# Seven-stage transformer stack: feed-forward, attention and mLSTM mixer, sparse attention, convolution

A Trainium2 kernel in Tile, and a series of changes to it. Each change is traced through the code, then its result is given.

The kernel keeps a 512 by 1024 activation transposed in eight `X` tiles and runs the stages of `STAGES` over it in order. Weights stream by DMA into a `raw` ring and are split into high and low F32R parts, so that `mm3` forms each product from three TensorE matmuls into PSUM. ScalarE and VectorE evacuate PSUM into tiles of the `big` pool, which has one slot per tag, and GpSimd takes part of the elementwise work. Generators in `side_work` and `slow_work` and functions in `deferred` interleave slower work with the projections. The framework derives every semaphore from the recorded tile accesses, and a tile takes its slot at its first write, after the earlier tile of that slot is released.

## The inputs

The reference program's inputs, by name, type and shape:

~~~text
x: float32 [1, 512, 1024]
ffn1_pre_g: float32 [1, 1024]
ffn1_w_gate: float32 [1, 1024, 2816]
ffn1_w_up: float32 [1, 1024, 2816]
ffn1_w_down: float32 [1, 2816, 1024]
ffn1_post_g: float32 [1, 1024]
mix_pre_g: float32 [1, 1024]
w_in: float32 [1, 1024, 10760]
conv_w: float32 [1, 4, 2048]
conv_b: float32 [1, 2048]
mlstm_i_bias: float32 [1, 4]
mlstm_f_bias: float32 [1, 4]
mlstm_head_g: float32 [1, 1024]
w_att_branch: float32 [1, 512, 1024]
w_mlstm_branch: float32 [1, 1024, 1024]
w_out: float32 [1, 1024, 1024]
mix_post_g: float32 [1, 1024]
ffn2_pre_g: float32 [1, 1024]
ffn2_w_gate: float32 [1, 1024, 2816]
ffn2_w_up: float32 [1, 1024, 2816]
ffn2_w_down: float32 [1, 2816, 1024]
ffn2_post_g: float32 [1, 1024]
c_2: float32 [1, 1024]
positions_2: int32 [1, 512]
ada_w_2: float32 [2, 1024, 6144]
ada_b_2: float32 [2, 6144]
norm1_g_2: float32 [2, 1024]
norm2_g_2: float32 [2, 1024]
attn_w_in_2: float32 [1, 1024, 2120]
attn_q_norm_g_2: float32 [1, 64]
attn_k_norm_g_2: float32 [1, 64]
idx_k_ln_g_2: float32 [1, 64]
idx_k_ln_b_2: float32 [1, 64]
attn_w_out_2: float32 [1, 1024, 1024]
conv_w_in_2: float32 [1, 1024, 3072]
conv_w_2: float32 [1, 3, 1024]
conv_w_out_2: float32 [1, 1024, 1024]
ffn_w_gate_2: float32 [2, 1024, 2816]
ffn_w_up_2: float32 [2, 1024, 2816]
ffn_w_down_2: float32 [2, 2816, 1024]
~~~

## The kernel

This version passes the check below. Parts that the changes do not touch are left out, as marked.

~~~python
import math
from contextlib import ExitStack
import numpy as np
import concourse.bass as bass
import concourse.tile as tile
from concourse import mybir
from concourse._compat import with_exitstack
F32 = mybir.dt.float32
F32R = mybir.dt.float32r
BF = mybir.dt.bfloat16
I32 = mybir.dt.int32
AF = mybir.ActivationFunctionType
ALU = mybir.AluOpType
AX = mybir.AxisListType
P = 128
S = 512
D = 1024
ND = D // P
NT = S // P
DFF = 2816
EPS = 1e-6
NEG = -1e30
STAGES = ("ffn1", "mix", "ffn2", "dsa", "ffn3", "conv", "ffn4")
MIX_COLS = {}
# ... lines 25 to 29 left out
DSA_COLS = {"q": 0, "k": 1024, "v": 1280, "qi": 1536, "ki": 2048, "wi": 2112}
C_ID, C_INV, C_PERM, C_ZSEL, C_EXP, C_MASK, C_ROPC, C_ROPS, C_END = (
    0, 128, 130, 258, 458, 714, 1866, 2378, 2890)
C_KEEP = C_PERM
# ... lines 34 to 60 left out
class Weights:
    NRAW, NHL = 3, 4
# ... lines 63 to 74 left out
    def load(self, n):
        for _ in range(n):
            self._load()
    def _load(self):
        src, kt, cols = self.chunks[self.n_load]
        t = self.rp.tile([P, kt, cols], F32, tag="raw", name=f"raw{self.n_load}")
        self.nc.sync.dma_start(t, src)
        self.raw[self.n_load] = t
        self.n_load += 1
    def _loads(self):
        whole = self.units[max(self.n_split - 1, 0)][1]
        while self.n_load < min(len(self.chunks), whole + self.NRAW):
            self._load()
    def pump(self, most=None):
        nc = self.nc
        todo = len(self.units) if most is None else most
        while self.n_split < min(len(self.units), self.n_done + 2 * self.NHL) and todo:
# ... lines 92 to 99 left out
            hi, lo = (p.tile(shape, F32R, tag=t, name=f"{t}{self.n_split}") for p, t in pools)
# ... lines 101 to 114 left out
    def done(self):
        self.n_ring -= not self.units[self.n_done][3]
        self.n_done += 1
        self.pump()
def chunk(w, k0, kt, c0, cols):
    return w[k0 * P:(k0 + kt) * P, c0:c0 + cols].rearrange("(k p) c -> p k c", p=P), kt, cols
def chunk_T(key, w, k0, kt, c0, cols):
    return key, [chunk(w, k0, kt, c0, cols)], [(0, (0, kt, c, min(c + P, cols)), False) for c in range(0, cols, P)]
def chunk_N(key, w, k0, kt, c0, cols):
    return key, [chunk(w, k0, kt, c0, cols)], [(0, (k, k + 2, 0, cols), False) for k in range(0, kt, 2)]
HALVES = ((0, 12), (12, 10))
def plan_out(key, w):
    plan = [chunk_T(key, w, 0, ND, c, 256) for c in range(0, D - 256, 256)]
    subs = [(0, (0, ND, 0, P), False)] + [(0, (k, k + ND // 2, P, 2 * P), True) for k in (0, ND // 2)]
    return plan + [(key, [chunk(w, 0, ND, D - 256, 256)], subs)]
def plan_ffn(n, wg, wu, wd, aside=True, first=False):
    plan = []
    for t0, nt in HALVES:
# ... lines 133 to 145 left out
def plan_mix(A):
    w = A["w_in"][0]
    C = MIX_COLS
# ... lines 149 to 155 left out
    def qk(n):
        return [chunk_T("mix", w, 0, ND, C["qk"] + o + 256 * n, 256) for o in (0, 1024)]
# ... lines 158 to 170 left out
def plan_dsa(A):
    w = A["attn_w_in_2"][0]
    C = DSA_COLS
# ... lines 174 to 187 left out
def body(ctx: ExitStack, tc: tile.TileContext, A: dict, consts: bass.AP, out: bass.AP,
# ... lines 189 to 192 left out
    cp = ctx.enter_context(tc.tile_pool(name="cst", bufs=1))
    bp = ctx.enter_context(tc.tile_pool(name="big", bufs=1))
    rawp = ctx.enter_context(tc.tile_pool(name="raw", bufs=Weights.NRAW))
    hlp = ctx.enter_context(tc.tile_pool(name="hl", bufs=Weights.NHL))
    tp = ctx.enter_context(tc.tile_pool(name="tmp", bufs=4))
    sp = ctx.enter_context(tc.tile_pool(name="side", bufs=2))
    sp1 = ctx.enter_context(tc.tile_pool(name="side1", bufs=2))
    cl = ctx.enter_context(tc.tile_pool(name="col", bufs=8))
    pmm = ctx.enter_context(tc.tile_pool(name="pmm", bufs=4, space=bass.MemoryType.PSUM))
    pbg = ctx.enter_context(tc.tile_pool(name="pbg", bufs=1, space=bass.MemoryType.PSUM))
    uniq = [0]
    def nm(s):
        uniq[0] += 1
        return f"{s}_{uniq[0]}"
    def big(tag, dt=F32, shape=(P, S)):
        return bp.tile(list(shape), dt, tag=tag, name=nm(tag))
    def tmp(shape=(P, S), dt=F32):
        return tp.tile(list(shape), dt, tag="t", name=nm("t"))
    def side(tag, shape, dt=F32):
        return sp.tile(list(shape), dt, tag=tag, name=nm(tag))
    def colt(shape=(P, 4)):
        return cl.tile(list(shape), F32, tag="col", name=nm("col"))
    def pm():
        return pmm.tile([P, S], F32, tag="mm", name=nm("mm"))
    def pb(tag):
        return pbg.tile([P, 1024], F32, tag=tag, name=nm(tag))
# ... lines 219 to 233 left out
    W = Weights(nc, rawp, hlp, (((sp, "ada_w"), (sp, "ada_w")), ((sp1, "wide"), (sp1, "wide"))), plan)
    pre = {"ffn1": "ffn1_pre_g", "mix": "mix_pre_g", "ffn2": "ffn2_pre_g"}
    cst = cp.tile([P, C_KEEP], F32, tag="cst", name="cst")
# ... lines 237 to 248 left out
    dram = ctx.enter_context(tc.tile_pool(name="dram", bufs=1, space=bass.MemoryType.DRAM))
    inv_col, sgn_col = cst[:, C_INV:C_INV + 1], cst[:, C_INV + 1:C_INV + 2]
    ones = cp.tile([P, P], F32, tag="ones", name="ones")
    nc.vector.memset(ones, 1.0)
    mhalf = cp.tile([P, 4], F32, tag="mhalf", name="mhalf")
    nc.vector.memset(mhalf, -0.5)
    masks = cp.tile([P, 1152], BF, tag="masks", name="masks")
# ... lines 256 to 274 left out
    gb = cp.tile([P, 1], F32, tag="gb", name="gb")
# ... lines 276 to 278 left out
    cA = cp.tile([P, P], F32, tag="cA", name="cA")
    cB = cp.tile([P, 76], F32, tag="cB", name="cB")
    g_cols = cp.tile([P, ND], F32, tag="g_cols", name="g_cols")
# ... lines 282 to 284 left out
    def gcol(n, d, n_cols=1):
        c = colA[n] + d
        return cA[:, c:c + n_cols]
    half_post = {}
    X = [big(f"X{d}") for d in range(ND)]
    table = [None]
    def act(o, i, f, **kw):
        want = "nle" if f in (AF.Exp, AF.Ln) else "silu" if f == AF.Silu else "sig" if f == AF.Sigmoid else "sin" if f == AF.Sin else None
        if want is not None and want != table[0]:
            if want == "nle":
                nc.scalar.preload_act_table_set("natural_log_exp_and_others")
            table[0] = want
        nc.scalar.activation(o, i, f, **kw)
    csilu = cp.tile([P, ND], F32, tag="csilu", name="csilu")
    def parameters():
        for rows, cols in ((rowsA, cA), (rowsB, cB)):
            ps = pb("B")
            nc.tensor.transpose(ps[:, :P], rows, ident)
            nc.vector.tensor_copy(cols, ps[:, :cols.shape[1]])
        for n in ("ffn1_post_g", "ffn2_post_g"):
            half_post[n] = cp.tile([P, ND], F32, tag="h" + n, name="h" + n)
            nc.vector.tensor_scalar(half_post[n], gcol(n, 0, ND), 0.5, None, op0=ALU.mult)
        act(csilu, cB[:, 64:72], AF.Silu)
        nc.gpsimd.dma_start(masks, consts[:, C_MASK:C_MASK + 1152])
        yield
    class Sums:
        def __init__(self, idle=False):
            self.acc = self.r = None
            self.idle = pm() if idle else None
            self.n = [0, 0]
            self.rest = {}
            self.work = {}
# ... lines 317 to 327 left out
        def add(self, t, final, eng=None, h=None, sq=None):
# ... lines 329 to 334 left out
            elif sq is not self.acc:
                (eng or nc.vector).tensor_tensor(self.acc[:, c], self.acc[:, c], sq[:, c], op=ALU.add)
        def to_columns(self, ps, todo, start=True):
            for i, (j, t, stop) in enumerate(todo):
                nc.tensor.matmul(ps[:, P * j:P * (j + 1)], t[:, P * j:P * (j + 1)], ones, start=start and i == 0,
                                 stop=stop, skip_group_check=True)
        def gather(self, h=None):
            blocks = range(NT) if h is None else range(2 * h, 2 * h + 2)
            rest = {j: self.rest.get(j // 2, self.rest.get(None)) for j in blocks}
            todo = [(j, self.acc, rest[j] is None) for j in blocks]
            todo += [(j, rest[j], True) for j in blocks if rest[j] is not None]
            if self.idle and h == 0:
                ps = self.idle
# ... lines 348 to 350 left out
            v, y = colt(), colt()
            c = slice(blocks[0], blocks[-1] + 1)
            nc.vector.tensor_scalar(v[:, c], ps[:, P * blocks[0]:P * blocks[-1] + 1:P], 1.0 / D, EPS,
                                    op0=ALU.mult, op1=ALU.add)
            nc.gpsimd.tensor_tensor(y[:, c], v[:, c], mhalf[:, c], op=ALU.pow)
            self.work[h] = ps, blocks, c, v, y
        def root(self, h=None):
            _, _, c, v, y = self.work[h]
            z = colt()
            self.r = self.r or colt()
            nc.vector.tensor_tensor(z[:, c], y[:, c], y[:, c], op=ALU.mult)
            nc.vector.scalar_tensor_tensor(z[:, c], v[:, c], -0.5, z[:, c], op0=ALU.mult, op1=ALU.mult)
            nc.vector.scalar_tensor_tensor(self.r[:, c], z[:, c], 1.5, y[:, c], op0=ALU.add, op1=ALU.mult)
        def spread(self, h=None):
            ps, blocks = self.work[h][:2]
            if ps is self.idle:
                ps = pb("A")
            for j in blocks:
                nc.tensor.matmul(ps[:, S + P * j:S + P * (j + 1)], self.r[:, j:j + 1].to_broadcast([P, P]),
                                 ident, start=True, stop=True)
            return ps[:, S:2 * S]
    def cols_of(h):
        return slice(0, S) if h is None else slice(256 * h, 256 * h + 256)
    def mm3(ps, whi, wlo, hhi, hlo, start, stop):
        nc.tensor.matmul(ps, whi, hhi, start=start, stop=False)
        nc.tensor.matmul(ps, whi, hlo, start=False, stop=False)
        nc.tensor.matmul(ps, wlo, hhi, start=False, stop=stop)
    side_work = []
    slow_work = []
# ... lines 380 to 390 left out
    def slow_step():
        if slow_work:
            try:
                next(slow_work[0])
            except StopIteration:
                slow_work.pop(0)
    def finish_side():
        while side_work or deferred:
            step()
# ... lines 400 to 409 left out
    def follow(*then):
        for f in then:
            if callable(f):
                f()
    beside = []
    opening = []
    def proj_T(key, n, rhs, evac, group=0, m=P, late=None, got=None, end=None):
        K = len(rhs)
# ... lines 418 to 421 left out
            def products(c, ks, h):
                (hi, lo), ps, t = parts[c], pss[c], cols_of(h)
                for k in ks:
                    mm3(ps[:hi.shape[2], t], hi[:, k, :], lo[:, k, :], rhs[k][0][:, t], rhs[k][1][:, t],
                        k == 0, k == K - 1)
# ... lines 427 to 469 left out
                def products(ps, ks, h):
                    t = cols_of(h)
                    for k in ks:
                        (hi, lo), kk = two[k // (K // 2)], k % (K // 2)
                        mm3(ps[:, t], hi[:, kk, :], lo[:, kk, :], rhs[k][0][:, t], rhs[k][1][:, t], k == 0, k == K - 1)
# ... lines 475 to 502 left out
        def second():
            for _ in half_maker(sums, make, 1, Rs):
                pass
# ... lines 506 to 513 left out
    def half_maker(sums, make, h, Rs):
        R = sums.spread(h)
# ... lines 516 to 549 left out
    def split(hi, lo, src):
        nc.scalar.copy(hi, src)
        nc.vector.tensor_tensor(lo, src, hi.bitcast(F32), op=ALU.subtract)
    def h_tiles():
        return [(big(f"H{d}", F32R), big(f"L{d}", F32R)) for d in range(ND)]
    xs = [Sums()]
    def x_square(d, h=None, idle=False):
        if d == 0 and not h and any(xs[0].n):
            xs[0] = Sums(idle)
        return xs[0].square(X[d], h)
    def x_done(d, h=None, soon=True, sq=None):
        sq = sq or x_square(d, h)
        xs[0].add(X[d], d == ND - 1 and (soon or h == 1), nc.gpsimd if d < 7 or h is not None else nc.vector, h, sq)
    def gain_only(n, first=False):
        H = h_tiles()
        def make(d, h=None):
            hi, lo = H[d]
            g, t = g_cols[:, d:d + 1] if first else gcol(n, d), cols_of(h)
            nc.scalar.activation(hi[:, t], X[d][:, t], AF.Copy, scale=g)
            return lambda: nc.vector.scalar_tensor_tensor(lo[:, t], X[d][:, t], g, hi.bitcast(F32)[:, t],
                                                          op0=ALU.mult, op1=ALU.subtract)
        return H, make
    def to_sbuf(ps, tag):
        t = big(tag)
        nc.scalar.copy(t, ps)
        return t
    left_over = []
    def times_norm(out, a, d, t, R, Rs):
        if d % 2:
            nc.gpsimd.tensor_tensor(out, a, Rs[:, t], op=ALU.mult)
        else:
            nc.vector.tensor_tensor(out, a, R[:, t], op=ALU.mult)
    def normed(gains, shift):
        H = h_tiles()
# ... lines 584 to 595 left out
    def ffn(key, H, late, down, end, closing=None):
        R = None
        def got(ps):
            nonlocal R
            R = to_sbuf(ps, "R")
# ... lines 601 to 621 left out
            def products(ps, parts, ks, h=None):
                t = cols_of(h)
                for k in ks:
                    (hi, lo), kk = parts[k // kh], k % kh
                    mm3(ps[:, t], hi[:, kk, :], lo[:, kk, :], acts[k][0][:, t], acts[k][1][:, t], k == 0, k == nt - 1)
# ... lines 627 to 688 left out
        def go_on():
            next(second)
        left_over.extend([go_on] * 4 + [lambda: (next(second), next(second, None))])
    def ffn_block1(n, H, following):
        F = [None] * ND
# ... lines 694 to 702 left out
        def closing():
            while slow_work:
                slow_step()
                yield
            if not following and "dsa" in stages:
                yield from modulation_end()
# ... lines 709 to 713 left out
    arow = cp.tile([P, P], F32, tag="arow", name="arow")
    brow = []
    modc = cp.tile([P, 96], F32, tag="modc", name="modc")
    gsc = cp.tile([P, 4, ND], F32, tag="gsc", name="gsc")
    def modulation(layers=(0, 1)):
        todo = [(layer, cg, k) for layer in layers for cg in range(8) for k in range(ND)]
        loaded = {}
        def load(i):
            if i < len(todo):
                layer, cg, k = todo[i]
                loaded[i] = side("ada_w", (P, 768))
                nc.gpsimd.dma_start(loaded[i], A["ada_w_2"][layer, k * P:(k + 1) * P, 768 * cg:768 * (cg + 1)])
# ... lines 726 to 736 left out
        for i, (layer, cg, k) in enumerate(todo):
            load(i + 1)
            w = loaded.pop(i)
            if k == 0:
                acc = sp1.tile([P, 768], F32, tag="wide", name=nm("wide"))
# ... lines 742 to 767 left out
    def mod(layer, what, d):
        c = 48 * layer + 8 * what + d
        return modc[:, c:c + 1]
    def ada_norm(layer, i):
        return normed(lambda d: gsc[:, 2 * layer + i, d:d + 1], lambda d: mod(layer, 3 * i, d))
    def gated(layer, i):
        def add(d, ps, h=None):
            t = cols_of(h)
            nc.vector.scalar_tensor_tensor(X[d][:, t], ps[:, t], mod(layer, 3 * i + 2, d), X[d][:, t],
                                           op0=ALU.mult, op1=ALU.add)
        return add
    final_stage = stages[-1]
    leaving, ripe = [], []
    def leave():
        if ripe:
            give(*ripe.pop(0))
        ripe.extend(leaving)
        leaving.clear()
    def give(d, h=None):
        ps = pb("B" if h != 1 else "A")
        js = range(NT) if h is None else range(2 * h, 2 * h + 2)
        for j in js:
            nc.tensor.transpose(ps[:, P * j:P * (j + 1)], X[d][:, P * j:P * (j + 1)], ident)
        o = tmp((P, NT, P))[:, js[0]:js[-1] + 1]
        nc.scalar.copy(o, ps[:, P * js[0]:P * (js[-1] + 1)])
        nc.sync.dma_start(out[0, P * js[0]:P * (js[-1] + 1), P * d:P * (d + 1)].rearrange("(j p) c -> p j c", p=P), o)
    def ffn_block2(key, layer, is_last):
        H = ada_norm(layer, 1)
# ... lines 796 to 806 left out
    def conv_block(layer):
        H = ada_norm(layer, 0)
        add = gated(layer, 0)
        Z = [(big(f"U{2 * i}", F32R), big(f"U{2 * i + 1}", F32R)) for i in range(ND)]
        hold = {}
        def evac(c, ps):
            dp, what, i = c // 6, (c % 6) // 2, c % 2
            d = 2 * dp + i
            if what == 0:
                hold[i] = tmp()
                nc.scalar.copy(hold[i], ps)
            elif what == 1:
                t = hold[i]
# ... lines 820 to 832 left out
        def evac_out(d, ps, h=None):
            add(d, ps, h)
            return lambda: x_done(d, h)
        proj_T("conv", ND, Z, evac_out, end=lambda: xs[0])
    def rstd_wide(out, v, t, scale, bias):
        act(t, v, AF.Ln, scale=scale, bias=bias)
        act(out, t, AF.Exp, scale=-0.5)
    def mixer(H, following):
        xsum = xs[0]
        keep = dram.tile([ND, P, S], F32, name="keep_x")
        ropc, rops = big("rc"), big("rs")
        nc.scalar.dma_start(ropc[0:32, :], consts[0:32, C_ROPC:C_ROPC + S])
        nc.scalar.dma_start(rops[0:32, :], consts[0:32, C_ROPS:C_ROPS + S])
        acol = cp.tile([P, NT, 4], F32, tag="acol", name="acol")
        gates_out = {}
        def gate_rows():
            z = gates[32:36]
            t1, t2 = side("sq", (P, S)), side("sq", (P, S))
            e, u = t1[32:36], t2[32:36]
            t3 = side("acc", (P, S))
            l = t3[32:36]
            nc.scalar.activation(u, z, AF.Abs)
            act(e, u, AF.Exp, scale=-1.0)
            nc.vector.tensor_scalar(u, e, 1.0, None, op0=ALU.add)
            act(l, u, AF.Ln)
            nc.vector.scalar_tensor_tensor(e, u, 1.0, e, op0=ALU.subtract, op1=ALU.subtract)
            yield
            nc.vector.reciprocal(u, u)
            nc.vector.tensor_tensor(e, e, u, op=ALU.mult)
            nc.vector.tensor_tensor(l, l, e, op=ALU.subtract)
            lf = t2[0:4]
            nc.vector.scalar_tensor_tensor(u, z, 0.0, l, op0=ALU.min, op1=ALU.subtract)
            nc.vector.tensor_copy(lf, u)
            yield
            one = t3[0:4]
            nc.vector.memset(one, 1.0)
            Fr, a = t1[0:4], gates[0:4]
            nc.vector.tensor_tensor_scan(Fr, one, lf, 0.0, op0=ALU.mult, op1=ALU.add)
            nc.vector.tensor_tensor(a, a, Fr, op=ALU.subtract)
            M = t2[0:4]
            nc.vector.tensor_tensor_scan(M, one, a, 0.0, op0=ALU.mult, op1=ALU.max)
            yield
            gio = gates_out["t"] = big("rc")
            nc.vector.tensor_scalar(gio[0:4], M, -1.0, None, op0=ALU.mult)
            nc.vector.tensor_tensor(Fr, Fr, M, op=ALU.add)
            act(Fr, Fr, AF.Exp, scale=-1.0)
            nc.vector.tensor_copy(gio[32:36], Fr)
            ps = pb("A")
            for j in range(NT):
                nc.tensor.transpose(ps[:, 4 * j:4 * j + 4], a[:, P * j:P * (j + 1)], ident[0:4, 0:4])
            nc.vector.tensor_copy(acol, ps[:, 0:16].rearrange("p (j h) -> p j h", h=4))
            yield
        va = {}
        R = None
        rcol = cp.tile([P, 2, 4], F32, tag="rcol", name="rcol")
        def norms(ps):
            nonlocal R
            R = to_sbuf(ps, "R")
            for d in range(ND):
                nc.sync.dma_start(keep[d], X[d])
            nc.vector.tensor_copy(rcol[:, 0], xsum.r)
            ps = pb("B")
            for r in range(4):
                nc.tensor.transpose(ps[:, P * r:P * (r + 1)], R[:, r:S:4], ident)
            nc.vector.tensor_copy(rcol[:, 1], ps[:, 0:S:P])
        wg_raw = tmp((P, ND, 8))
        nc.scalar.dma_start(wg_raw, A["w_in"][0][:, MIX_COLS["i"]:MIX_COLS["i"] + 8].rearrange("(k p) c -> p k c", p=P))
        att = [(big(f"F{2 * i}", F32R), big(f"F{2 * i + 1}", F32R)) for i in range(4)]
        QK = {}
        def att_heads(hh):
            q, k = QK[hh][:3], QK[hh][3:]
            vc = slice(P * hh, P * (hh + 1))
            sc = P ** -0.5
            def scores(r):
                ps = pb("A")
                rs = slice(P * r, P * (r + 1))
                nc.tensor.matmul(ps[:, 0:512], q[0][:, rs], k[0], start=True, stop=True)
                nc.tensor.matmul(ps[:, 512:640], q[1][:, rs], k[1][:, rs], start=True, stop=True)
                nc.tensor.matmul(ps[:, 640:768], q[2][:, rs], k[2][:, rs], start=True, stop=True)
                pr = side("ada_w", (P, 768))
                m0, m, l = colt((P, 1)), colt((P, 1)), colt((P, 1))
# ... lines 914 to 919 left out
                nc.vector.reciprocal(l, l)
                nc.gpsimd.tensor_scalar(pr, pr, l, 0.0, op0=ALU.mult, op1=ALU.add)
                return pr
            def transposed(pr):
                ps = pb("B")
                for b in range(6):
                    nc.tensor.transpose(ps[:, P * b:P * (b + 1)], pr[:, P * b:P * (b + 1)], ident)
                pt = sp1.tile([P, 768], F32, tag="wide", name=nm("wide"))
                nc.scalar.copy(pt, ps[:, 0:768])
                return ps[:, 768:896], pt
            def values(r, ps, pt):
# ... lines 931 to 933 left out
                hi, lo = att[hh]
                nc.scalar.copy(hi[:, r:S:4], ps)
                nc.vector.tensor_tensor(lo[:, r:S:4], ps, hi.bitcast(F32)[:, r:S:4], op=ALU.subtract)
            last = None
# ... lines 938 to 969 left out
        for hh in range(4):
            base = 6 * (hh % 2)
            QK[hh] = [big(f"U{base + i}") for i in range(6)]
            def evac(c, ps, hh=hh):
# ... lines 974 to 981 left out
                nc.vector.stream_shuffle(t2[0:32], x1, [(i + 16) % 32 for i in range(32)])
                nc.gpsimd.tensor_tensor(t1[0:32], x1, ropc[0:32], op=ALU.mult)
                nc.gpsimd.tensor_tensor(t2[0:32], t2[0:32], rops[0:32], op=ALU.mult)
                sums_of_two.append(lambda: nc.vector.tensor_tensor(x1, t1[0:32], t2[0:32], op=ALU.add))
                if hh:
# ... lines 987 to 996 left out
        def evac_ga(d, ps):
            part[d] = big(f"X{d}")
            nc.vector.tensor_tensor(part[d], ps, R, op=ALU.mult)
        proj_T("mix", ND, H, evac_ga)
        def att_gates():
            for d in range(ND):
                act(part[d], part[d], AF.Sigmoid)
                if d % 2:
                    yield
        side_work.append(att_gates())
        qk = {}
        def qk_tile(n, i, is_k):
            o = 4 * n + i + 2 * is_k
            return big(f"U{o}" if o < 12 else f"U{o + 8}")
# ... lines 1011 to 1022 left out
                qk[n, is_k, i] = y
            return evac
        vm = {}
        ml_raw = {}
        W.pool_lo = True
        proj_T("mix", 4, H, evac_qk(0))
        def mlstm_head(n):
            q = [qk[n, 0, 0], qk[n, 0, 1]]
            k = [qk[n, 1, 0], qk[n, 1, 1]]
            sel = ident[0:4, n:n + 1].to_broadcast([4, P])
            sel2 = ident[32:36, 32 + n:33 + n].to_broadcast([4, P])
            gio = gates_out["t"]
            ps = pb("A")
            nc.tensor.matmul(ps[:, 0:S], sel, gio[0:4], start=True, stop=True)
            nc.tensor.matmul(ps[:, S:2 * S], sel2, gio[32:36], start=True, stop=True)
            E0, E1 = side("ada_w", (P, 768)), side("ada_w", (P, 768))
            em = side("sq", (P, S))
            where = [(E0, 0), (E1, 0), (E0, 512), (E1, 384)]
            for j in range(NT):
                t, o = where[j]
                act(t[:, o:o + S - P * j], ps[:, P * j:S], AF.Exp, bias=acol[:, j, n:n + 1])
                nc.gpsimd.affine_select(t[:, o:o + P], t[:, o:o + P], pattern=[[1, P]], base=0,
                                        channel_multiplier=-1, compare_op=ALU.is_ge, fill=0.0)
            nc.scalar.copy(em, ps[:, S:2 * S])
            yield
            for i in range(2):
# ... lines 1049 to 1053 left out
            def score(ps, o, j):
                for i in range(2):
                    nc.tensor.matmul(ps[:, o:o + S - P * j], k[i][:, P * j:P * (j + 1)], q[i][:, P * j:],
                                     start=(i == 0), stop=(i == 1))
            def weigh(t, ps):
                nc.vector.scalar_tensor_tensor(t, ps, 1.0 / 16.0, t, op0=ALU.mult, op1=ALU.mult)
# ... lines 1060 to 1072 left out
            for i in range(2):
                c0 = 256 * (n % 2) + P * i
                for j in range(NT):
                    t, o = where[j]
                    nc.tensor.matmul(num[:, S * i + P * j:S * (i + 1)], vm[n // 2, j][:, c0:c0 + P],
                                     t[:, o:o + S - P * j], start=(j == 0), stop=(j == NT - 1))
            for j in range(NT):
                t, o = where[j]
                nc.tensor.matmul(den[:, P * j:], ones, t[:, o:o + S - P * j], start=(j == 0), stop=(j == NT - 1))
            ab = side("sq", (P, S))
            nc.scalar.activation(ab, den, AF.Abs)
# ... lines 1084 to 1087 left out
            for i, s in enumerate((s0, s1)):
                nc.scalar.copy(raw[i], num[:, S * i:S * (i + 1)])
                nc.scalar.activation(s, num[:, S * i:S * (i + 1)], AF.Square)
            nc.vector.tensor_tensor(s0, s0, s1, op=ALU.add)
            yield
            ps = pb("A")
            nc.tensor.matmul(ps[:, 0:S], ones, s0, start=True, stop=True)
            nc.vector.tensor_tensor(em, em, ps[:, 0:S], op=ALU.add)
            act(s1, em, AF.Ln, scale=1.0 / 256.0)
# ... lines 1097 to 1106 left out
        for g in range(2):
            for j in range(NT):
                vm[g, j] = big(f"U{12 + 4 * g + j}")
            proj_N("mix", ND, lambda k, j: (H[k][0][:, P * j:P * (j + 1)], H[k][1][:, P * j:P * (j + 1)]),
# ... lines 1111 to 1117 left out
        def sig(c, ps):
            s = gated_by[c] = tmp()
            nc.vector.tensor_tensor(s, ps, R, op=ALU.mult)
            act(s, s, AF.Sigmoid)
        proj_T("mix", ND, att, lambda d, ps: nc.vector.tensor_tensor(part[d], part[d], ps, op=ALU.mult))
        ML = [None] * ND
# ... lines 1124 to 1132 left out
            def tag(j, is_k):
                o = 4 * n + j + 2 * is_k
                return f"U{o}" if o < 12 else f"U{o + 8}"
# ... lines 1136 to 1159 left out
        F = [None] * ND
        sums = Sums()
        def evac_out(d, ps, h=None):
            t = cols_of(h)
            if not h:
                F[d] = big(f"F{d}")
            nc.scalar.copy(F[d][:, t], ps[:, t])
            return lambda: sums.add(F[d], d == ND - 1, nc.gpsimd if d < 7 else nc.vector, h)
        proj_T("mix", ND, merged, evac_out, group=4, end=lambda: sums)
        H, make = gain_only(following) if following else (None, None)
# ... lines 1170 to 1172 left out
    def angles():
        pos = big("F0", I32)
        nc.gpsimd.dma_start(pos, A["positions_2"].to_broadcast([P, S]))
        ang, k = big("F1"), big("F2")
        nc.vector.tensor_copy(ang, pos)
        nc.vector.tensor_scalar(ang, ang, inv_col, None, op0=ALU.mult)
        cos, sin = big("rc"), big("rs")
        magic = 12582912.0
        two_pi = 2.0 * math.pi
# ... lines 1182 to 1203 left out
    def newton(y, v, scale, t):
        nc.vector.tensor_tensor(t, y, y, op=ALU.mult)
        nc.vector.scalar_tensor_tensor(t, v, -0.5 * scale, t, op0=ALU.mult, op1=ALU.mult)
        nc.vector.scalar_tensor_tensor(y, t, 1.5, y, op0=ALU.add, op1=ALU.mult)
    def dsa_block(layer):
        some = sp1.tile([P, 768], F32, tag="wide", name="dsa_consts")
        nc.scalar.dma_start(some[:, 0:C_MASK - C_ZSEL], consts[:, C_ZSEL:C_MASK])
        H = ada_norm(layer, 0)
        cos, sin = trig["cos"], trig["sin"]
        wscale = 8.0 ** -0.5 * 64.0 ** -0.5
        def rope(out, raw, n=P, then=None):
            t = tmp()[0:n]
            for a in range(0, n, 64):
                nc.sync.dma_start(t[a:a + 32], raw[a + 32:a + 64])
                nc.sync.dma_start(t[a + 32:a + 64], raw[a:a + 32])
            nc.gpsimd.tensor_tensor(out, raw, cos[0:n], op=ALU.mult)
            def rest():
                nc.gpsimd.tensor_tensor(t, t, sin[0:n], op=ALU.mult)
                def last():
                    nc.vector.tensor_tensor(out, out, t, op=ALU.add)
                    if then:
                        then()
                deferred.append(last)
            deferred.append(rest)
        QI = [big(f"U{i}") for i in range(4)]
        HALF = [slice(64 * i, 64 * i + 64) for i in range(2)]
        ki = big("U4")
        KD = [big(f"U{6 + g}") for g in range(4)]
        def evac_qi(c, ps):
            raw = tmp()
            nc.scalar.copy(raw, ps)
            rope(QI[c], raw)
        ready = []
        wcol = cp.tile([P, P], F32, tag="arow", name="wcol")[:, 0:8 * NT].rearrange("p (j h) -> p j h", h=8)
        def evac_ki(c, ps):
            raw = big("F4")
            nc.scalar.copy(raw[0:72], ps[0:72])
            x = raw[0:64]
            def rest():
                both = pb("A")
                pw, p1 = both[:, 0:S], both[:, S:2 * S]
                for j in range(NT):
                    nc.tensor.transpose(pw[:, 72 * j:72 * (j + 1)], raw[0:72, P * j:P * (j + 1)], ident[0:72, 0:72])
                nc.tensor.matmul(p1[0:64], ones[0:64, 0:64], x, start=True, stop=True)
                nc.vector.scalar_tensor_tensor(x, p1[0:64], -1.0 / 64, x, op0=ALU.mult, op1=ALU.add)
                nc.vector.tensor_scalar(wcol, pw[:, 0:288].rearrange("p (j c) -> p j c", c=72)[:, :, 64:72],
                                        wscale, None, op0=ALU.mult)
                v, y = side("sq", (P, S))[0:64], side("sq", (P, S))[0:64]
                nc.scalar.activation(v, x, AF.Square)
                def more():
                    p2 = pb("A")[:, 0:S]
                    nc.tensor.matmul(p2[0:64], ones[0:64, 0:64], v, start=True, stop=True)
                    nc.vector.tensor_scalar(v, p2[0:64], 1.0 / 64, EPS, op0=ALU.mult, op1=ALU.add)
                    act(y, v, AF.Ln)
                    act(y, y, AF.Exp, scale=-0.5)
                    newton(y, v, 1.0, side("acc", (P, S))[0:64])
                    nc.vector.tensor_tensor(x, x, y, op=ALU.mult)
                    z = tmp()[0:64]
                    nc.vector.tensor_scalar(z, x, cB[0:64, 74:75], cB[0:64, 75:76], op0=ALU.mult, op1=ALU.add)
                    def last():
                        for i in range(2):
                            nc.scalar.copy(ki[HALF[i]], x)
                        deferred.append(lambda: deferred.append(lambda: ready.append(True)))
                    rope(x, z, 64, last)
                deferred.append(more)
            deferred.append(rest)
        proj_T("dsa", 5, H, lambda c, ps: evac_qi(c - 1, ps) if c else evac_ki(c, ps), group=4)
        sel = [None] * NT
        sel_t = big("U22", BF, (P, 2, S))
        sel_u = big("U23", BF, (P, 2, S))
        sel[0] = masks[:, 896:1024]
        TAKEN = -3e38
        marks = {}
        def score(*heads):
            parts = []
            for j, h in heads:
                n = P * (j + 1)
                if h == 0:
                    marks[j] = big(f"F{j}")
                both = pb("A") if not parts else None
                for i in range(2):
                    ps = both[:, S * i:S * i + n] if both is not None else pm()[:, 0:n]
                    nc.tensor.matmul(ps, QI[h // 2][HALF[i], P * j:P * (j + 1)], ki[HALF[i], 0:n],
                                     start=True, stop=True)
                    parts.append((j, h + i, ps))
            for j, h, ps in parts:
                n = P * (j + 1)
                sc = marks[j]
                w = wcol[:, j, h:h + 1]
                t = side("sq", (P, S))
                nc.scalar.activation(t[:, 0:n], ps, AF.Relu)
                if h == 0:
# ... lines 1296 to 1299 left out
                if h == 7:
                    dg = sc[:, P * j:n]
                    nc.gpsimd.affine_select(dg, dg, pattern=[[-1, P]], base=0, channel_multiplier=1,
                                            compare_op=ALU.is_ge, fill=NEG)
        PLAN = ((6, 0), (6, 0), (4, 4), (0, 4), (0, 4), (0, 4))
        to_score = [(j, h) for j in (1, 2, 3) for h in (0, 2, 4, 6)]
        def select():
            def some_scores():
                if ready and to_score:
                    score(*[to_score.pop(0) for _ in range(min(2, len(to_score)))])
# ... lines 1310 to 1317 left out
            def some_rounds(*many):
                todo = [rounds(*x) for x in many if x[1]]
                while todo:
                    todo = [x for x in todo if next(x, True) is None]
            def taken(j):
                sel[j] = sel_t[:, j - 1] if j < 3 else sel_u[:, 0]
                n = P * (j + 1)
                nc.vector.tensor_scalar(sel[j][:, 0:n], marks[j][:, 0:n], -2e38, NEG, op0=ALU.is_gt, op1=ALU.mult)
            while len(to_score) > 8:
                some_scores()
# ... lines 1328 to 1341 left out
        def squares(t, ps, start, stop):
            sq = side("acc", (P, S))
            nc.scalar.activation(sq, ps, AF.Square)
            def add():
                nc.tensor.matmul(ss[0:20, 0:S] if t >= 2 else ss[0:20, S:2 * S], zsel[:, t, :], sq,
                                 start=start, stop=stop)
            deferred.append(add)
        kraw = [big("F5"), big("F0")]
        def evac_k(c, ps):
            nc.scalar.activation(kraw[c], ps, AF.Copy, scale=cB[:, 73:74])
            squares(c, ps, c == 0, c == 1)
            if c == 0:
                return
            def rest():
                v, y = tmp()[0:4], sp1.tile([P, 768], F32, tag="wide", name=nm("wide"))[0:4, 0:S]
                nc.vector.tensor_scalar(v, ss[0:4, S:2 * S], 1.0 / 64, EPS, op0=ALU.mult, op1=ALU.add)
                act(y, v, AF.Ln)
                act(y, y, AF.Exp, scale=-0.5)
                newton(y, v, 1.0, tmp()[0:4])
                def copies(g):
                    o = kraw[g // 2][HALF[g % 2]]
                    for i in range(2):
                        nc.scalar.copy(KD[g][HALF[i]], o)
                    if g < 3:
                        deferred.append(lambda: copies(g + 1))
                def more():
                    for t in range(2):
                        p1 = pm()
                        nc.tensor.matmul(p1, kexp[t], y, start=True, stop=True)
                        o, z = kraw[t], side("ada_w", (P, 768))[:, 0:S]
                        nc.vector.tensor_tensor(z, o, p1, op=ALU.mult)
                        rope(o, z, then=(lambda: copies(0)) if t else None)
                deferred.append(more)
            deferred.append(lambda: deferred.append(lambda: deferred.append(rest)))
        side_work.append(select())
        W.pool_lo = True
        proj_T("dsa", 2, H, evac_k)
        Q = [big(f"U{14 + i}") for i in range(8)]
        def evac_q(c, ps):
            raw = side("ada_w", (P, 768))[:, 0:S]
            nc.scalar.activation(raw, ps, AF.Copy, scale=cB[:, 72:73])
            squares(2 + c, ps, c == 0, c == 7)
            rope(Q[c], raw)
        V = [big("F6"), big("F7")]
        def evac_v(c, ps):
            raw = tmp()
            nc.scalar.copy(raw, ps)
            def rest():
                pt = pm()
                for j in range(NT):
                    nc.tensor.transpose(pt[:, P * j:P * (j + 1)], raw[:, P * j:P * (j + 1)], ident)
                for jj in range(2):
                    nc.scalar.copy(V[jj].rearrange("p (j c) -> p j c", j=2)[:, :, P * c:P * (c + 1)],
                                   pt[:, 256 * jj:256 * (jj + 1)].rearrange("p (j c) -> p j c", j=2))
            deferred.append(rest)
        rows, rq = big("F4"), big("R", F32, (P, 80))
        def sums_out():
            step()
            nc.scalar.copy(rows[0:20], ss[0:20, 0:S])
        def roots():
            ps = pm()
            for j in range(NT):
                nc.tensor.transpose(ps[:, 20 * j:20 * (j + 1)], rows[0:20, P * j:P * (j + 1)], ident[0:20, 0:20])
            v, t = tmp(), tmp()
            nc.vector.tensor_scalar(v[:, 0:80], ps[:, 0:80], 1.0 / 64, EPS, op0=ALU.mult, op1=ALU.add)
# ... lines 1407 to 1414 left out
        O = [(big(f"H{i}", F32R), big(f"L{i}", F32R)) for i in range(8)]
        units = [(j, hp) for hp in range(8) for j in (1, 2)] + [(j, hp) for hp in range(8) for j in (3, 0)]
        probs, trans = {}, {}
        def scores(u):
            j, hp = units[u]
            n = P * (j + 1)
            pss = []
            for i in range(2):
                ps = pm()
                nc.tensor.matmul(ps[:, 0:n], Q[hp][HALF[i], P * j:n], KD[hp // 2][HALF[i], 0:n], start=True, stop=True)
                pss.append(ps)
            prs, l = [], colt((P, 2))
            for i in range(2):
                pr = (tmp() if u % 2 else side(("acc", "sq")[i], (P, S)))[:, 0:n]
                m = colt((P, 1))
                c = 20 * j + 4 + 2 * hp + i
                nc.vector.tensor_tensor_reduce(pr, pss[i][:, 0:n], sel[j][:, 0:n], rq[:, c:c + 1], 3e38, ALU.add,
                                               ALU.min, m)
                act(pr, pr, AF.Exp, scale=-1.0, bias=m, accum_out=l[:, i:i + 1])
                prs.append(pr)
            probs[u] = prs, l
        def divided(u):
            prs, l = probs[u]
            nc.vector.reciprocal(l, l)
            for i, pr in enumerate(prs):
                nc.gpsimd.tensor_scalar(pr, pr, l[:, i:i + 1], 0.0, op0=ALU.mult, op1=ALU.add)
        def transposed(u):
            j, hp = units[u]
            n = P * (j + 1)
            ps = pb("AB"[u % 2])
            for i, pr in enumerate(probs.pop(u)[0]):
                for b in range(j + 1):
                    nc.tensor.transpose(ps[:, S * i + P * b:S * i + P * (b + 1)], pr[:, P * b:P * (b + 1)], ident)
            trans[u] = []
            for i in range(2):
                pt = side("ada_w", (P, 768)) if i else sp1.tile([P, 768], F32, tag="wide", name=nm("wide"))
                nc.scalar.copy(pt[:, 0:n], ps[:, S * i:S * i + n])
                trans[u].append(pt)
        def values(u):
            j, hp = units[u]
            pts = trans.pop(u)
            ob = pm()
            kv = hp // 2
            for b in range(j + 1):
                for i in range(2):
                    nc.tensor.matmul(ob[64 * i:64 * i + 64, 0:P],
                                     V[b // 2][:, 256 * (b % 2) + 64 * kv:256 * (b % 2) + 64 * kv + 64],
                                     pts[i][:, P * b:P * (b + 1)], start=(b == 0), stop=(b == j))
            t = slice(P * j, P * (j + 1))
            nc.scalar.copy(O[hp][0][:, t], ob[:, 0:P])
            nc.vector.tensor_tensor(O[hp][1][:, t], ob[:, 0:P], O[hp][0].bitcast(F32)[:, t], op=ALU.subtract)
        for u in range(len(units) + 5):
            if 0 <= u - 5:
# ... lines 1468 to 1472 left out
            if u < len(units):
                while sel[units[u][0]] is None:
                    step()
                scores(u)
# ... lines 1477 to 1480 left out
        def evac_out(d, ps, h=None):
            add(d, ps, h)
            return lambda: x_done(d, h)
        proj_T("dsa", ND, O, evac_out, group=4, end=lambda: xs[0])
    H, make = gain_only(pre[stages[0]], True) if stages[0] in pre else (None, None)
    los = {}
    def turned(d, ps):
        for j in range(NT):
            nc.tensor.transpose(ps[:, P * j:P * (j + 1)], xn[d][:, j], ident)
        return ps
    def copied(d, ps):
        nc.vector.tensor_copy(X[d], ps)
    def rounded(d):
        if make:
            los[d] = make(d)
    def remains(*ds):
        for d in ds:
            los.pop(d, lambda: None)()
# ... lines 1499 to 1512 left out
    def second_half(d, tag):
# ... lines 1514 to 1522 left out
        else:
            for i in range(4, ND):
                x_done(i)
    W.pool_lo = True
    first_half()
    W.pool_lo = False
# ... lines 1529 to 1542 left out
    for n, st in enumerate(stages):
        following = pre.get(stages[n + 1]) if n + 1 < len(stages) else None
        if st in ("ffn1", "ffn2"):
# ... lines 1546 to 1549 left out
            H = ffn_block1(st, H, following)
        elif st == "mix":
            H = mixer(H, following)
# ... lines 1553 to 1575 left out
_INS = ['x', 'ffn1_pre_g', 'ffn1_w_gate', 'ffn1_w_up', 'ffn1_w_down', 'ffn1_post_g', 'mix_pre_g',
# ... lines 1577 to 1582 left out
def build(inputs, first=0, last=len(STAGES)):
# ... lines 1584 to 1586 left out
    for name in _INS:
        a = np.ascontiguousarray(inputs[name])
        arrays[f"in_{name}_dram"] = a
        A[name] = nc.dram_tensor(f"in_{name}_dram", a.shape, mybir.dt.from_np(a.dtype), kind="ExternalInput").ap()
    arrays["consts_dram"] = shape_constants()
    consts = nc.dram_tensor("consts_dram", arrays["consts_dram"].shape, F32, kind="ExternalInput").ap()
    out = nc.dram_tensor("out_0_dram", (1, S, D), F32, kind="ExternalOutput").ap()
# ... lines 1594 to 1596 left out
def kernel(**inputs):
    from concourse.bass_utils import run_bass_kernel_spmd
    nc, arrays = build(inputs)
    r = run_bass_kernel_spmd(nc, [arrays], core_ids=[0])
    return r.results[0]["out_0_dram"]
~~~

## The check

Each version is built for the chip and then run in the instruction-level simulator with its race detector on. The run must end, and the outputs must be finite and agree with the reference within bounds. A version can fail by a data race (a PSUM bank conflict among them), a semaphore race, a deadlock, NaN or inf, wrong values, a read of memory that it has not written, or a refusal by the build. The simulator fills memory that was never written with NaN and refuses most reads of bytes that still belong to an earlier tile. Tile gives a tile its slot at its first write; tiles of one tag take their slots in the order in which the code first writes them, while other ready work may be reordered; a deadlock over slots is found when the kernel is built.

## Change 1, to the kernel above

~~~diff
--- before.py
+++ after.py
@@ -366,8 +366,7 @@
             if ps is self.idle:
                 ps = pb("A")
             for j in blocks:
-                nc.tensor.matmul(ps[:, S + P * j:S + P * (j + 1)], self.r[:, j:j + 1].to_broadcast([P, P]),
-                                 ident, start=True, stop=True)
+                nc.tensor.transpose(ps[:, S + P * j:S + P * (j + 1)], self.r[:, j:j + 1].to_broadcast([P, P]), ident)
             return ps[:, S:2 * S]
     def cols_of(h):
         return slice(0, S) if h is None else slice(256 * h, 256 * h + 256)
@@ -843,8 +842,8 @@
         ropc, rops = big("rc"), big("rs")
         nc.scalar.dma_start(ropc[0:32, :], consts[0:32, C_ROPC:C_ROPC + S])
         nc.scalar.dma_start(rops[0:32, :], consts[0:32, C_ROPS:C_ROPS + S])
-        acol = cp.tile([P, NT, 4], F32, tag="acol", name="acol")
-        gates_out = {}
+        gcols = cp.tile([P, 3, NT, 4], F32, tag="acol", name="acol")
+        acol = gcols[:, 0]
         def gate_rows():
             z = gates[32:36]
             t1, t2 = side("sq", (P, S)), side("sq", (P, S))
@@ -872,15 +871,19 @@
             M = t2[0:4]
             nc.vector.tensor_tensor_scan(M, one, a, 0.0, op0=ALU.mult, op1=ALU.max)
             yield
-            gio = gates_out["t"] = big("rc")
+            gio = big("rc")
             nc.vector.tensor_scalar(gio[0:4], M, -1.0, None, op0=ALU.mult)
             nc.vector.tensor_tensor(Fr, Fr, M, op=ALU.add)
             act(Fr, Fr, AF.Exp, scale=-1.0)
             nc.vector.tensor_copy(gio[32:36], Fr)
             ps = pb("A")
             for j in range(NT):
-                nc.tensor.transpose(ps[:, 4 * j:4 * j + 4], a[:, P * j:P * (j + 1)], ident[0:4, 0:4])
-            nc.vector.tensor_copy(acol, ps[:, 0:16].rearrange("p (j h) -> p j h", h=4))
+                t = slice(P * j, P * (j + 1))
+                nc.tensor.transpose(ps[:, 4 * j:4 * j + 4], a[:, t], ident[0:4, 0:4])
+                for i in range(2):
+                    o = 16 * (i + 1) + 4 * j
+                    nc.tensor.transpose(ps[:, o:o + 4], gio[32 * i:32 * i + 4, t], ident[32 * i:32 * i + 4, 32 * i:32 * i + 4])
+            nc.vector.tensor_copy(gcols, ps[:, 0:48].rearrange("p (i j h) -> p i j h", i=3, h=4))
             yield
         va = {}
         R = None
@@ -1029,12 +1032,11 @@
         def mlstm_head(n):
             q = [qk[n, 0, 0], qk[n, 0, 1]]
             k = [qk[n, 1, 0], qk[n, 1, 1]]
-            sel = ident[0:4, n:n + 1].to_broadcast([4, P])
-            sel2 = ident[32:36, 32 + n:33 + n].to_broadcast([4, P])
-            gio = gates_out["t"]
             ps = pb("A")
-            nc.tensor.matmul(ps[:, 0:S], sel, gio[0:4], start=True, stop=True)
-            nc.tensor.matmul(ps[:, S:2 * S], sel2, gio[32:36], start=True, stop=True)
+            for i in range(2):
+                for j in range(NT):
+                    o = S * i + P * j
+                    nc.tensor.transpose(ps[:, o:o + P], gcols[:, i + 1, j, n:n + 1].to_broadcast([P, P]), ident)
             E0, E1 = side("ada_w", (P, 768)), side("ada_w", (P, 768))
             em = side("sq", (P, S))
             where = [(E0, 0), (E1, 0), (E0, 512), (E1, 384)]
@@ -1226,18 +1228,22 @@
                 deferred.append(last)
             deferred.append(rest)
         QI = [big(f"U{i}") for i in range(4)]
-        HALF = [slice(64 * i, 64 * i + 64) for i in range(2)]
-        ki = big("U4")
-        KD = [big(f"U{6 + g}") for g in range(4)]
+        kiA, kiB = big("U4"), big("U5")
+        KZ = [(big(f"U{6 + 2 * g}"), big(f"U{7 + 2 * g}")) for g in range(4)]
+        def zeros(a, b):
+            nc.gpsimd.memset(a[64:128], 0.0)
+            nc.gpsimd.memset(b[0:64], 0.0)
         def evac_qi(c, ps):
             raw = tmp()
             nc.scalar.copy(raw, ps)
             rope(QI[c], raw)
+            zeros(*KZ[c])
         ready = []
         wcol = cp.tile([P, P], F32, tag="arow", name="wcol")[:, 0:8 * NT].rearrange("p (j h) -> p j h", h=8)
         def evac_ki(c, ps):
             raw = big("F4")
             nc.scalar.copy(raw[0:72], ps[0:72])
+            zeros(kiA, kiB)
             x = raw[0:64]
             def rest():
                 both = pb("A")
@@ -1261,8 +1267,8 @@
                     z = tmp()[0:64]
                     nc.vector.tensor_scalar(z, x, cB[0:64, 74:75], cB[0:64, 75:76], op0=ALU.mult, op1=ALU.add)
                     def last():
-                        for i in range(2):
-                            nc.scalar.copy(ki[HALF[i]], x)
+                        nc.scalar.copy(kiA[0:64], x)
+                        nc.scalar.copy(kiB[64:128], x)
                         deferred.append(lambda: deferred.append(lambda: ready.append(True)))
                     rope(x, z, 64, last)
                 deferred.append(more)
@@ -1283,7 +1289,7 @@
                 both = pb("A") if not parts else None
                 for i in range(2):
                     ps = both[:, S * i:S * i + n] if both is not None else pm()[:, 0:n]
-                    nc.tensor.matmul(ps, QI[h // 2][HALF[i], P * j:P * (j + 1)], ki[HALF[i], 0:n],
+                    nc.tensor.matmul(ps, QI[h // 2][:, P * j:P * (j + 1)], (kiA, kiB)[i][:, 0:n],
                                      start=True, stop=True)
                     parts.append((j, h + i, ps))
             for j, h, ps in parts:
@@ -1359,9 +1365,9 @@
                 act(y, y, AF.Exp, scale=-0.5)
                 newton(y, v, 1.0, tmp()[0:4])
                 def copies(g):
-                    o = kraw[g // 2][HALF[g % 2]]
-                    for i in range(2):
-                        nc.scalar.copy(KD[g][HALF[i]], o)
+                    (a, b), o = KZ[g], kraw[g // 2][64 * (g % 2):64 * (g % 2) + 64]
+                    nc.scalar.copy(a[0:64], o)
+                    nc.scalar.copy(b[64:128], o)
                     if g < 3:
                         deferred.append(lambda: copies(g + 1))
                 def more():
@@ -1421,7 +1427,7 @@
             pss = []
             for i in range(2):
                 ps = pm()
-                nc.tensor.matmul(ps[:, 0:n], Q[hp][HALF[i], P * j:n], KD[hp // 2][HALF[i], 0:n], start=True, stop=True)
+                nc.tensor.matmul(ps[:, 0:n], Q[hp][:, P * j:n], KZ[hp // 2][i][:, 0:n], start=True, stop=True)
                 pss.append(ps)
             prs, l = [], colt((P, 2))
             for i in range(2):
@@ -1442,10 +1448,10 @@
             j, hp = units[u]
             n = P * (j + 1)
             ps = pb("AB"[u % 2])
+            trans[u] = []
             for i, pr in enumerate(probs.pop(u)[0]):
                 for b in range(j + 1):
                     nc.tensor.transpose(ps[:, S * i + P * b:S * i + P * (b + 1)], pr[:, P * b:P * (b + 1)], ident)
-            trans[u] = []
             for i in range(2):
                 pt = side("ada_w", (P, 768)) if i else sp1.tile([P, 768], F32, tag="wide", name=nm("wide"))
                 nc.scalar.copy(pt[:, 0:n], ps[:, S * i:S * i + n])
~~~

The change swaps broadcast matmuls in `spread` and `mlstm_head` for transposes, moves the gate rows into a column tile `gcols`, replaces the half-partition operands `ki` and `KD` by zero-padded `kiA`, `kiB` and `KZ`, and moves `trans[u] = []`. Two things are to be checked: whether the `gate_rows` transposes from partitions 0 and 32 may share one PSUM bank, and whether every padded half holds zeros when read.

`ps = pb("A")` in `gate_rows` is `[P, 1024]` F32, which is two PSUM banks of 512 columns. For each `j` the loop issues three transposes: `a[:, t]` to column 4j, `gio[0:4, t]` to 16 + 4j and `gio[32:36, t]` to 32 + 4j. The largest `o` is 44, so all twelve outputs lie in the first bank, each on 128 partitions.

The first two contract over partitions 0-3 and the third over 32-35, so they use row tiles 0 and 32. All stand next to each other on TensorE, which runs different row tiles concurrently; its issue order does not separate their writes. The Trainium skill's PSUM page says that such writes to one bank and quadrant collide unless software orders them, with an error from four fp32 columns up. These have four. At j = 0 the writes at `o` = 16 and `o` = 32 are the first such pair.

The padded halves hold: `zeros` fills one half of `kiA`, `kiB` and each `KZ` tile, and the key copies fill the other. The collision stands in `mix`, ahead of `dsa`.

Verdict: it fails with a data race.

Result: the version failed with a data race.

~~~text
PsumBankConflict: PSUM bank conflict (core 0): PE WRITE(A_618_5382) and the earlier PE WRITE(A_618_5382) both use PSUM bank 4, partitions 0-31, and nothing orders them: the earlier instruction is PE instruction #3169 and engine PE is only synchronized with PE instructions through #3143. PSUM collision: two Tensor Engine matmuls from different row tiles (stationary operands at SBUF partitions 0 and 32, tiling mode 32x128) write the same PSUM bank quadrant (partitions 0-127 and 0-127) without ordering. The PE array runs different row tiles of one tiling mode concurrently; on trn2 this is NRT error 1004 (PSUM_COLLISION) at 4 or more fp32 columns per matmul and silently wrong sums at 1-2 columns. Order the two with a semaphore wait, or put them on different banks. (neuron-cc's scheduler fences such pairs, in a pass concourse does not run; Tile serializes the accesses to each PSUM bank.)
[cut]
~~~

## Change 2, to the kernel above

~~~diff
--- before.py
+++ after.py
@@ -1226,18 +1226,22 @@
                 deferred.append(last)
             deferred.append(rest)
         QI = [big(f"U{i}") for i in range(4)]
-        HALF = [slice(64 * i, 64 * i + 64) for i in range(2)]
-        ki = big("U4")
-        KD = [big(f"U{6 + g}") for g in range(4)]
+        kiA, kiB = big("U4"), big("U5")
+        KZ = [(big(f"U{6 + 2 * g}"), big(f"U{7 + 2 * g}")) for g in range(4)]
+        def zeros(a, b):
+            nc.gpsimd.memset(a[64:128], 0.0)
+            nc.gpsimd.memset(b[0:64], 0.0)
         def evac_qi(c, ps):
             raw = tmp()
             nc.scalar.copy(raw, ps)
             rope(QI[c], raw)
+            zeros(*KZ[c])
         ready = []
         wcol = cp.tile([P, P], F32, tag="arow", name="wcol")[:, 0:8 * NT].rearrange("p (j h) -> p j h", h=8)
         def evac_ki(c, ps):
             raw = big("F4")
             nc.scalar.copy(raw[0:72], ps[0:72])
+            zeros(kiA, kiB)
             x = raw[0:64]
             def rest():
                 both = pb("A")
@@ -1261,8 +1265,8 @@
                     z = tmp()[0:64]
                     nc.vector.tensor_scalar(z, x, cB[0:64, 74:75], cB[0:64, 75:76], op0=ALU.mult, op1=ALU.add)
                     def last():
-                        for i in range(2):
-                            nc.scalar.copy(ki[HALF[i]], x)
+                        nc.scalar.copy(kiA[0:64], x)
+                        nc.scalar.copy(kiB[64:128], x)
                         deferred.append(lambda: deferred.append(lambda: ready.append(True)))
                     rope(x, z, 64, last)
                 deferred.append(more)
@@ -1283,7 +1287,7 @@
                 both = pb("A") if not parts else None
                 for i in range(2):
                     ps = both[:, S * i:S * i + n] if both is not None else pm()[:, 0:n]
-                    nc.tensor.matmul(ps, QI[h // 2][HALF[i], P * j:P * (j + 1)], ki[HALF[i], 0:n],
+                    nc.tensor.matmul(ps, QI[h // 2][:, P * j:P * (j + 1)], (kiA, kiB)[i][:, 0:n],
                                      start=True, stop=True)
                     parts.append((j, h + i, ps))
             for j, h, ps in parts:
@@ -1359,9 +1363,9 @@
                 act(y, y, AF.Exp, scale=-0.5)
                 newton(y, v, 1.0, tmp()[0:4])
                 def copies(g):
-                    o = kraw[g // 2][HALF[g % 2]]
-                    for i in range(2):
-                        nc.scalar.copy(KD[g][HALF[i]], o)
+                    (a, b), o = KZ[g], kraw[g // 2][64 * (g % 2):64 * (g % 2) + 64]
+                    nc.scalar.copy(a[0:64], o)
+                    nc.scalar.copy(b[64:128], o)
                     if g < 3:
                         deferred.append(lambda: copies(g + 1))
                 def more():
@@ -1421,7 +1425,7 @@
             pss = []
             for i in range(2):
                 ps = pm()
-                nc.tensor.matmul(ps[:, 0:n], Q[hp][HALF[i], P * j:n], KD[hp // 2][HALF[i], 0:n], start=True, stop=True)
+                nc.tensor.matmul(ps[:, 0:n], Q[hp][:, P * j:n], KZ[hp // 2][i][:, 0:n], start=True, stop=True)
                 pss.append(ps)
             prs, l = [], colt((P, 2))
             for i in range(2):
@@ -1442,6 +1446,7 @@
             j, hp = units[u]
             n = P * (j + 1)
             ps = pb("AB"[u % 2])
+            trans[u] = []
             for i, pr in enumerate(probs.pop(u)[0]):
                 for b in range(j + 1):
                     nc.tensor.transpose(ps[:, S * i + P * b:S * i + P * (b + 1)], pr[:, P * b:P * (b + 1)], ident)
~~~

The change replaces `ki` and `KD` by zero-padded tiles `kiA`, `kiB` and `KZ`, contracts both score products over all 128 partitions, and adds an earlier `trans[u] = []`. Two things are to be checked: whether all 128 partitions of each padded tile hold keys or zeros before a matmul reads them, and whether the single slots of `U5` and `U10` to `U13` are free when `zeros` first writes them.

`proj_T("dsa", 5, H, ...)` sends c = 0 to `evac_ki` and c = 1 to 4 to `evac_qi(c - 1, ps)`. So `zeros(kiA, kiB)` runs once and `zeros(*KZ[c])` runs for each of the four pairs, writing `a[64:128]` and `b[0:64]`. `last` copies keys into `kiA[0:64]` and `kiB[64:128]`; `copies(g)`, chained for g = 0 to 3, fills `a[0:64]` and `b[64:128]`. The key copies stand where the copies into `ki` and `KD` stood, and `zeros` runs ahead of them, so in the code's order every partition is written before a matmul reads it. `rope` writes `QI` and `Q` on all 128 partitions, and the zero rows cancel the other head's 64, so each product equals the former half contraction.

`big` gives each tag one slot. The printed `U` tags of `dsa_block` are U0-U3 for `QI`, U4 and U5 for the `ki` pair, U6-U13 for `KZ`, U14-U21 for `Q` and U22-U23 for `sel_t` and `sel_u`, with no tag shared. Earlier tiles of U5 and U10-U13 belong to earlier stages, and the memset takes the slot only after the release that depends on all their accesses. The extra `trans[u] = []` precedes every append.

Verdict: it passes the check.

Result: the version passed the check.

## Change 3, on top of change 2

~~~diff
--- before.py
+++ after.py
@@ -366,8 +366,7 @@
             if ps is self.idle:
                 ps = pb("A")
             for j in blocks:
-                nc.tensor.matmul(ps[:, S + P * j:S + P * (j + 1)], self.r[:, j:j + 1].to_broadcast([P, P]),
-                                 ident, start=True, stop=True)
+                nc.tensor.transpose(ps[:, S + P * j:S + P * (j + 1)], self.r[:, j:j + 1].to_broadcast([P, P]), ident)
             return ps[:, S:2 * S]
     def cols_of(h):
         return slice(0, S) if h is None else slice(256 * h, 256 * h + 256)
@@ -843,8 +842,8 @@
         ropc, rops = big("rc"), big("rs")
         nc.scalar.dma_start(ropc[0:32, :], consts[0:32, C_ROPC:C_ROPC + S])
         nc.scalar.dma_start(rops[0:32, :], consts[0:32, C_ROPS:C_ROPS + S])
-        acol = cp.tile([P, NT, 4], F32, tag="acol", name="acol")
-        gates_out = {}
+        gcols = cp.tile([P, 3, NT, 4], F32, tag="acol", name="acol")
+        acol = gcols[:, 0]
         def gate_rows():
             z = gates[32:36]
             t1, t2 = side("sq", (P, S)), side("sq", (P, S))
@@ -872,15 +871,20 @@
             M = t2[0:4]
             nc.vector.tensor_tensor_scan(M, one, a, 0.0, op0=ALU.mult, op1=ALU.max)
             yield
-            gio = gates_out["t"] = big("rc")
+            gio = big("rc")
             nc.vector.tensor_scalar(gio[0:4], M, -1.0, None, op0=ALU.mult)
             nc.vector.tensor_tensor(Fr, Fr, M, op=ALU.add)
             act(Fr, Fr, AF.Exp, scale=-1.0)
             nc.vector.tensor_copy(gio[32:36], Fr)
             ps = pb("A")
             for j in range(NT):
-                nc.tensor.transpose(ps[:, 4 * j:4 * j + 4], a[:, P * j:P * (j + 1)], ident[0:4, 0:4])
-            nc.vector.tensor_copy(acol, ps[:, 0:16].rearrange("p (j h) -> p j h", h=4))
+                t = slice(P * j, P * (j + 1))
+                nc.tensor.transpose(ps[:, 4 * j:4 * j + 4], a[:, t], ident[0:4, 0:4])
+                for i in range(2):
+                    o = S * i + 4 * j + (0 if i else 16)
+                    nc.tensor.transpose(ps[:, o:o + 4], gio[32 * i:32 * i + 4, t], ident[32 * i:32 * i + 4, 32 * i:32 * i + 4])
+            nc.vector.tensor_copy(gcols[:, 0:2], ps[:, 0:32].rearrange("p (i j h) -> p i j h", i=2, h=4))
+            nc.vector.tensor_copy(gcols[:, 2], ps[:, S:S + 16].rearrange("p (j h) -> p j h", h=4))
             yield
         va = {}
         R = None
@@ -1029,12 +1033,11 @@
         def mlstm_head(n):
             q = [qk[n, 0, 0], qk[n, 0, 1]]
             k = [qk[n, 1, 0], qk[n, 1, 1]]
-            sel = ident[0:4, n:n + 1].to_broadcast([4, P])
-            sel2 = ident[32:36, 32 + n:33 + n].to_broadcast([4, P])
-            gio = gates_out["t"]
             ps = pb("A")
-            nc.tensor.matmul(ps[:, 0:S], sel, gio[0:4], start=True, stop=True)
-            nc.tensor.matmul(ps[:, S:2 * S], sel2, gio[32:36], start=True, stop=True)
+            for i in range(2):
+                for j in range(NT):
+                    o = S * i + P * j
+                    nc.tensor.transpose(ps[:, o:o + P], gcols[:, i + 1, j, n:n + 1].to_broadcast([P, P]), ident)
             E0, E1 = side("ada_w", (P, 768)), side("ada_w", (P, 768))
             em = side("sq", (P, S))
             where = [(E0, 0), (E1, 0), (E0, 512), (E1, 384)]
@@ -1450,7 +1453,6 @@
             for i, pr in enumerate(probs.pop(u)[0]):
                 for b in range(j + 1):
                     nc.tensor.transpose(ps[:, S * i + P * b:S * i + P * (b + 1)], pr[:, P * b:P * (b + 1)], ident)
-            trans[u] = []
             for i in range(2):
                 pt = side("ada_w", (P, 768)) if i else sp1.tile([P, 768], F32, tag="wide", name=nm("wide"))
                 nc.scalar.copy(pt[:, 0:n], ps[:, S * i:S * i + n])
~~~

The change turns the broadcast matmuls in `spread` and `mlstm_head` into transposes, keeps the gate rows as columns in `gcols`, filled from two PSUM banks, and drops the later `trans[u] = []`. Two things are to be checked: whether transposes from `gio[0:4]` and `gio[32:36]` write separate banks, and whether transposing a broadcast `gcols` column gives every partition the row that the selector matmul gave.

`ps = pb("A")` spans two PSUM banks of 512 F32 columns. `a[:, t]` and `gio[0:4, t]`, both contracted over partitions 0-3, go to columns 4j and 16 + 4j, which is 0 to 31 in the first bank. `gio[32:36, t]` has `o` = S + 4j, columns 512 to 527 in the second. In this loop row tiles 0 and 32 therefore never write one bank, however they overlap. The two `tensor_copy` calls read exactly `ps[:, 0:32]` and `ps[:, S:S + 16]`, all written on 128 partitions.

So `gcols[p, i + 1, j, n]` holds `gio` row 32i + n at position 128j + p, and `acol` holds the transposed `a`. A transpose forms in.T times the identity; with a broadcast column, output column q holds `gcols[q, i + 1, j, n]` in every partition. At `o` = S·i + 128j this is row 32i + n of `gio`, the row that the selector matmul spread over `ps[:, 0:S]` or `ps[:, S:2 * S]`.

The same identity makes `spread` put column j of `self.r` in every partition. `trans[u]` is still emptied before its two appends.

Verdict: it passes the check.

Result: the version passed the check.

## Change 4, to the kernel above

~~~diff
--- before.py
+++ after.py
@@ -366,8 +366,7 @@
             if ps is self.idle:
                 ps = pb("A")
             for j in blocks:
-                nc.tensor.matmul(ps[:, S + P * j:S + P * (j + 1)], self.r[:, j:j + 1].to_broadcast([P, P]),
-                                 ident, start=True, stop=True)
+                nc.tensor.transpose(ps[:, S + P * j:S + P * (j + 1)], self.r[:, j:j + 1].to_broadcast([P, P]), ident)
             return ps[:, S:2 * S]
     def cols_of(h):
         return slice(0, S) if h is None else slice(256 * h, 256 * h + 256)
~~~

The change replaces the matmul against `ident` in `spread` by a transpose of the same broadcast column of `self.r`. Two things are to be checked: whether the transpose of the broadcast operand leaves the same value of `self.r` in every partition of each block, and whether its write to `ps[:, S:2 * S]` leaves intact whatever is still to be read from `ps`.

`self.r[:, j:j + 1].to_broadcast([P, P])` has the value r[k, j] in all 128 columns of partition k. The matmul formed that operand's transpose times `ident`, so output column n held r[n, j] in every partition. The Trainium skill's TensorE page gives the transpose as `in.T @ identity`, which is the same expression. Each block still writes 128 columns from S + 128j, and blocks 2h and 2h + 1 cover the 256 columns of `cols_of(h)`; with `h` None the four blocks cover 512.

`to_columns` writes `ps[:, P * j:P * (j + 1)]` for j up to 3: columns 0 to 511, 2048 bytes, the first bank. `gather` takes one column of each block from there into `v`. `spread` writes columns 512 to 1023, the second bank, and replaces the one-bank `self.idle` by `pb("A")` first. A transpose's clearing of written-bits stays within the bank that it writes and leaves data alone, so the sums remain intact. The blocks in the second bank are disjoint and none accumulates, so a later block disturbs no earlier one.

Verdict: it passes the check.

Result: the version passed the check.
